# A change to a kernel

A Trainium2 kernel in Tile. Each change is traced through the code before it is run; then its result is given, and at the end why.

## The inputs

From the reference program:

~~~python
D_MODEL = 1024
BATCH = 1
SEQ = 2048
DEPTH = 1
CHUNK = 64
Q_BLOCK = 128
ATTN_WIDTH = D_MODEL // 2
ATTN_HEADS = 4
ATTN_SUB_DIM = ATTN_WIDTH // (2 * ATTN_HEADS)
ATTN_V_DIM = 2 * ATTN_SUB_DIM
SSM_WIDTH = D_MODEL // 2
SSM_GROUP = 16
SSM_GROUPS = SSM_WIDTH // SSM_GROUP
SSM_STATE = 64
REL_BUCKETS = 32
REL_MAX_DIST = 128
EPS = 1e-6
DT_MIN = 1e-3
DT_MAX = 1e-1
IN_SIZES = [ATTN_WIDTH, ATTN_WIDTH, ATTN_HEADS * ATTN_V_DIM, ATTN_WIDTH,
            SSM_WIDTH, SSM_WIDTH, 2 * D_MODEL]
IN_COLS = sum(IN_SIZES)
IN_SPLITS = [sum(IN_SIZES[:i + 1]) for i in range(len(IN_SIZES) - 1)]
kernel_name = "hybrid_diffattn_s5_gated_merge"
_first_inputs = setup_inputs
_narrow_inputs = setup_inputs
~~~

The reference program's inputs, by name, type and shape:

~~~text
x: float32 [1, 2048, 1024]
norm_gain: float32 [1, 1024]
w_in: float32 [1, 1024, 5120]
merge_gate_b: float32 [1, 2048]
q_norm_gain: float32 [1, 64]
k_norm_gain: float32 [1, 64]
lambda_q1: float32 [1, 64]
lambda_k1: float32 [1, 64]
lambda_q2: float32 [1, 64]
lambda_k2: float32 [1, 64]
diff_subln_gain: float32 [1, 128]
rel_bias_table: float32 [32, 4]
ssm_A_re: float32 [1, 32, 64]
ssm_A_im: float32 [1, 32, 64]
ssm_log_dt: float32 [1, 32]
ssm_B_re: float32 [1, 32, 64, 16]
ssm_B_im: float32 [1, 32, 64, 16]
ssm_C_re: float32 [1, 32, 16, 64]
ssm_C_im: float32 [1, 32, 16, 64]
ssm_D: float32 [1, 32, 16]
ssm_glu_w: float32 [1, 512, 512]
ssm_glu_b: float32 [1, 512]
proj_attn: float32 [1, 512, 1024]
proj_ssm: float32 [1, 512, 1024]
w_out: float32 [1, 1024, 1024]
~~~

## The kernel

This version passes the check below. Parts that the changes do not touch are left out, as marked.

~~~python
from contextlib import ExitStack
import concourse.bass as bass
import concourse.tile as tile
from concourse import mybir
F32 = mybir.dt.float32
F32R = mybir.dt.float32r
I32 = mybir.dt.int32
AF = mybir.ActivationFunctionType
ALU = mybir.AluOpType
AX = mybir.AxisListType
PSUM = bass.MemoryType.PSUM
DRAM = bass.MemoryType.DRAM
EPS = 1e-6
T = 2048
NTB = 4
TB = 512
def f(ap):
    return ap.bitcast(F32)
class K:
    pass
RINGS = {"S": 3, "T": 2, "F": 2, "e0": 3, "e1": 2, "at": 8}
ORDER = [list(range(8))] * 3 + [list(range(8))[::-1]]
TAIL = [3, 0, 1, 2]
def split3(nc, out, wh, wl, xh, xl, start, stop):
    nc.tensor.matmul(out, wh, xh, start=start, stop=False)
    nc.tensor.matmul(out, wh, xl, start=False, stop=False)
    nc.tensor.matmul(out, wl, xh, start=False, stop=stop)
def block_ones(nc, k, c, bo):
    nc.gpsimd.memset(bo, 0.0)
    for i in range(0, 128, 32):
        nc.gpsimd.memset(bo[i:i + 32, i:i + 32], 1.0 / 64)
    k.bones = c.tile([128, 128], F32R, name="bones")
    nc.vector.tensor_copy(k.bones, bo)
    nc.gpsimd.memset(bo, 1.0)
    nc.vector.tensor_copy(k.ones, bo)
def consts(tc, k, I):
    nc = tc.nc
    nc.scalar.preload_act_table_set("natural_log_exp_and_others")
    c = k.cp
    k.ident = c.tile([128, 128], F32, name="ident")
    k.ones = c.tile([128, 128], F32R, name="ones")
    with tc.tile_pool(name="c0", bufs=1, side="right", reuse_waits="tile") as c0:
        block_ones(nc, k, c, c0.tile([128, 128], F32, name="bo"))
    small = c.tile([128, 8 + 2 + 2 + 16 + 1 + 4], F32, name="small")
    nc.sync.dma_start(small, I["small"])
    k.gain = small[:, 0:8]
    k.qg = c.tile([128, 2], F32, name="qg")
    nc.vector.tensor_scalar(out=k.qg, in0=small[:, 8:10], scalar1=-0.125, scalar2=None, op0=ALU.mult)
    k.kg = small[:, 10:12]
    k.hmb = c.tile([128, 16], F32, name="hmb")
    nc.vector.tensor_scalar(out=k.hmb, in0=small[:, 12:28], scalar1=0.5, scalar2=None, op0=ALU.mult)
    k.sgain = c.tile([128, 1], F32, name="sgain")
    nc.vector.tensor_scalar(out=k.sgain, in0=small[:, 28:29], scalar1=0.8 * 128 ** 0.5, scalar2=None, op0=ALU.mult)
    k.mhalf = c.tile([128, 2], F32, name="mhalf")
    nc.gpsimd.memset(k.mhalf, -0.5)
    k.hglub = c.tile([128, 4], F32, name="hglub")
    nc.vector.tensor_scalar(out=k.hglub, in0=small[:, 29:33], scalar1=0.5, scalar2=None, op0=ALU.mult)
def scratch(tc, k):
    d = k.dp
    k.QT, k.KT = ([d.tile([2, 2, 2, 64, T], F32R, name=f"{n}{i}") for i in range(2)] for n in "QK")
    k.QS, k.KS = ([x[h // 2][h % 2] for h in range(4)] for x in (k.QT, k.KT))
    k.VT = [d.tile([2, 128, 16, 128], F32, name=f"VT{i}") for i in range(2)]
    k.VS = [k.VT[h // 2][h % 2] for h in range(4)]
    k.US = [d.tile([128, 8, 256], F32, name=f"US{i}") for i in range(4)]
    k.SA = [d.tile([128, T], F32, name=f"SA{i}") for i in range(4)]
    k.SG = [d.tile([128, T], F32, name=f"SG{i}") for i in range(4)]
    k.TM = [d.tile([128, T], F32, name=f"TM{i}") for i in range(16)]
def newton(nc, k, pool, t, w, out, c=1.0, tags=("n", "n"), bufs=2):
    y = pool.tile([128, w], F32, tag=tags[0], bufs=bufs, name="nw_y")
    a = pool.tile([128, w], F32, tag=tags[1], bufs=bufs, name="nw_a")
    nc.scalar.activation(out=y, in_=t, func=AF.Ln, scale=c ** -2)
    nc.scalar.activation(out=y, in_=y, func=AF.Exp, scale=-0.5)
    nc.vector.tensor_tensor(out=a, in0=y, in1=t, op=ALU.mult)
    nc.vector.scalar_tensor_tensor(out=a, in0=a, scalar=-0.5 * c ** -2, in1=y, op0=ALU.mult, op1=ALU.mult)
    nc.vector.scalar_tensor_tensor(out=out, in0=a, scalar=1.5, in1=y, op0=ALU.add, op1=ALU.mult)
def phase1(tc, k, I, mid):
    nc = tc.nc
    with ExitStack() as es:
        def pool(name, bufs, e=es, **kw):
            kw = kw or {"side": "right"}
            return e.enter_context(tc.tile_pool(name=name, bufs=bufs, reuse_waits="tile", **kw))
        rp, k.wp = pool("rp", 1), pool("wp", 1)
        pm = pool("pm", 6, space=PSUM)
        hh, hl = [None] * NTB, [None] * NTB
        for t in reversed(range(NTB)):
            hp = pool(f"hp{t}", 1)
            hh[t] = hp.tile([128, 8, TB], F32R, name=f"hh{t}")
            hl[t] = hp.tile([128, 8, TB], F32R, name=f"hl{t}")
        E = rp.tile([128, T], F32, name="E")
        rc = k.cp.tile([128, 16], F32, name="rc")
        BUFS = {"x": 4, "s": 2, "q": 2, "t": 2, "n": 2, "o": 2, "v": 2}
        W = {}
        def et(tag, name, dtype=F32):
            return k.ep.tile([128, TB], dtype, tag=tag, name=name, bufs=BUFS[tag])
        def load_w(g, eng=None):
            W[g] = []
            for i in range(4):
                if i % 2 == 0:
                    wh, wl = (k.wp.tile([128, 4, 256], F32R, tag="wl", bufs=4, name="w") for _ in range(2))
                    W[g].append((wh, wl))
                raw = k.wp.tile([128, 2, 256], F32, tag="wraw", bufs=3, name="wraw")
                o = slice(2 * (i % 2), 2 * (i % 2) + 2)
                nc.scalar.dma_start(raw, I["win"][g][:, 2 * i:2 * i + 2])
                if eng:
                    eng.tensor_copy(wh[:, o], raw)
                else:
                    nc.scalar.copy(wh[:, o], raw)
                (eng or nc.gpsimd).tensor_tensor(out=wl[:, o], in0=raw, in1=f(wh[:, o]), op=ALU.subtract)
                yield
        def load_w1(c, tag="wl"):
            it = steps_w1(c, tag)
            w = next(it)
            steps(it, 2)
            return w
        def steps_w1(c, tag, eng=None):
            w = wh, wl = [k.wp.tile([128, 8, 128], F32R, tag=tag, bufs=4, name="w1") for _ in range(2)]
            yield w
            for i in range(2):
                raw = k.wp.tile([128, 4, 128], F32, tag="wraw", bufs=3, name="wraw")
                o = slice(4 * i, 4 * i + 4)
                nc.scalar.dma_start(raw, I["win"][c // 2][:, o, 128 * (c % 2):128 * (c % 2) + 128])
                if eng:
                    eng.tensor_copy(wh[:, o], raw)
                else:
                    nc.scalar.copy(wh[:, o], raw)
                nc.vector.tensor_tensor(out=wl[:, o], in0=raw, in1=f(wh[:, o]), op=ALU.subtract)
                yield
        def wk(g, kk):
            return [w[:, kk % 4] for w in W[g][kk // 4]]
        def load_x(t):
            acc = et("t", "acc")
            xs = {}
            lag = 2
            def square(kk):
                sq = acc if kk == 0 else et("q", "sq")
                nc.scalar.activation(out=sq, in_=xs[kk], func=AF.Square)
                if kk:
                    nc.gpsimd.tensor_tensor(out=acc, in0=acc, in1=sq, op=ALU.add)
            for kk in range(8):
                xs[kk] = et("x", "xs")
                (nc.scalar if t else nc.sync).dma_start(xs[kk], I["xT"][kk * 128:(kk + 1) * 128, t * TB:(t + 1) * TB])
                gc = k.gain[:, kk:kk + 1]
                nc.scalar.activation(out=hh[t][:, kk], in_=xs[kk], func=AF.Copy, scale=gc)
                nc.vector.scalar_tensor_tensor(out=hl[t][:, kk], in0=xs[kk], scalar=gc, in1=f(hh[t][:, kk]),
                                               op0=ALU.mult, op1=ALU.subtract)
                if kk >= lag:
                    square(kk - lag)
                yield
            for kk in range(8 - lag, 8):
                square(kk)
            ms = k.pF.tile([128, TB], F32, tag="F", bufs=k.NF, name="msx")
            sh, sl = et("s", "sh", F32R), et("s", "sl", F32R)
            hilo(nc, sh, acc, sl)
            nc.tensor.matmul(ms, k.ones, sh, start=True, stop=False)
            nc.tensor.matmul(ms, k.ones, sl, start=False, stop=True)
            e, r = E[:, t * TB:(t + 1) * TB], rc[:, 4 * t:4 * t + 4]
            nc.vector.tensor_scalar(out=e, in0=ms, scalar1=EPS / 1024, scalar2=EPS * EPS, op0=ALU.mult, op1=ALU.add)
            sq = et("q", "sq")
            for b in range(4):
                o = slice(128 * b, 128 * b + 128)
                nc.vector.tensor_tensor_reduce(out=sq[:, o], in0=e[:, o], in1=k.ident, scale=1.0, scalar=0.0,
                                               op0=ALU.mult, op1=ALU.add, accum_out=r[:, b:b + 1])
            newton(nc, k, k.cp, r, 4, r, EPS ** 0.5, ("rc_y", "rc_a"), 1)
            yield
        def proj1(w, t, ps):
            for kk in range(8):
                split3(nc, ps, w[0][:, kk], w[1][:, kk], hh[t][:, kk], hl[t][:, kk], kk == 0, kk == 7)
        def qk(w, t, gcol, dst, between):
            ps, sq = [], []
            for i in range(2):
                ps.append(pm.tile([128, TB], F32, tag="pm", name="ps_qk"))
                proj1(w[i], t, ps[i])
                sq.append(et("q", "sq"))
                nc.scalar.activation(out=sq[i], in_=ps[i], func=AF.Square)
                between(i)
                if i == 0:
                    later()
            nc.vector.tensor_tensor(out=sq[0], in0=sq[0], in1=sq[1], op=ALU.add)
            sh, sl = et("s", "sh", F32R), et("s", "sl", F32R)
            hilo(nc, sh, sq[0], sl, nc.vector)
            pending.append(lambda: qk_norm(t, gcol, dst, ps, sh, sl))
        pending = []
        def later():
            if pending:
                pending.pop()()
        def qk_norm(t, gcol, dst, ps, sh, sl):
            ms = k.pF.tile([128, TB], F32, tag="F", bufs=k.NF, name="ms")
            nc.tensor.matmul(ms, k.bones, sh, start=True, stop=False)
            nc.tensor.matmul(ms, k.bones, sl, start=False, stop=True)
            tt = et("t", "tt")
            nc.vector.tensor_tensor(out=tt, in0=ms, in1=E[:, t * TB:(t + 1) * TB], op=ALU.add)
            newton(nc, k, k.ep, tt, TB, tt)
            ts = slice(t * TB, (t + 1) * TB)
            dst = dst.rearrange("h s l (i f) t -> i l (h s) f t", i=2)
            for i in range(2):
                q = et("t", "q") if i == 0 else tt
                nc.vector.scalar_tensor_tensor(out=q, in0=ps[i], scalar=gcol[:, i:i + 1], in1=tt, op0=ALU.mult, op1=ALU.mult)
                qh = et("o", "qh", F32R)
                hilo(nc, qh, q, eng=nc.vector)
                nc.sync.dma_start(f(dst[i, 0, :, :, ts]), f(qh))
                nc.sync.dma_start(f(dst[i, 1, :, :, ts]), q)
        def value(g, b):
            t, o = b // 4, (b % 4) * 128
            ps = pm.tile([128, 256], F32, tag="pm", name="ps_v")
            for kk in range(8):
                xh, xl = hh[t][:, kk, o:o + 128], hl[t][:, kk, o:o + 128]
                wh, wl = wk(g, kk)
                nc.tensor.matmul(ps, xh, wh, start=kk == 0, stop=False)
                nc.tensor.matmul(ps, xh, wl, start=False, stop=False)
                nc.tensor.matmul(ps, xl, wh, start=False, stop=kk == 7)
            v = k.ep.tile([128, 2, 128], F32, tag="v", bufs=BUFS["v"], name="v")
            nc.scalar.activation(out=v, in_=ps.rearrange("p (h d) -> p h d", h=2), func=AF.Copy, scale=rc[:, b:b + 1])
            nc.sync.dma_start(k.VT[g - 4][:, :, b].rearrange("h p d -> p h d"), v)
        def steps(it, n=1):
            for _ in range(n):
                next(it, None)
        with ExitStack() as e1:
            k.ep = pool("ep", 1, e1)
            x = load_x(0)
            w2 = [steps_w1(i, "wh", nc.vector) for i in range(2)]
# ... lines 221 to 225 left out
            nc.sync.dma_start(k.ident, I["ident"])
# ... lines 227 to 230 left out
            for g in range(2):
# ... lines 232 to 234 left out
                for t in range(NTB):
                    x = load_x(t + 1) if g == 0 and t + 1 < NTB else iter(())
                    n = (4, 0) if t == NTB - 1 else (2, 2)
                    b = iter(range(4 * t, 4 * t + 4))
                    def between(i):
                        for _ in range(n[i]):
                            steps(x, 2)
                            value(4 + g, next(b))
                        steps(x, 1 + 8 * i)
                    qk(w, t, k.qg, k.QT[g], between)
            for g in range(2, 4):
                w = [load_w1(2 * g + i, "wh") for i in range(2)]
                wu = [load_w1(12 + 2 * g + i) for i in range(2)]
                def state(i, t):
                    u = et("x", "u").rearrange("p (a c) -> p a c", a=8)
                    ps = pm.tile([128, TB], F32, tag="pm", name="ps_u")
                    proj1(wu[i], t, ps)
                    v = lambda x: x.rearrange("p (c a) -> p c a", a=8)
                    nc.vector.tensor_tensor(out=u[:, ::-1].rearrange("p a c -> p c a"), in0=v(ps), in1=v(R), op=ALU.mult)
                    nc.sync.dma_start(k.US[2 * (g - 2) + i][:, :, 64 * t:64 * t + 64], u)
                for t in range(NTB):
                    R = et("x", "R")
                    newton(nc, k, k.ep, E[:, t * TB:(t + 1) * TB], TB, R, EPS ** 0.5)
                    def between(i):
                        if t < NTB - 1:
                            state(i, t)
                        elif i:
                            state(0, t)
                            state(1, t)
                    qk(w, t, k.kg, k.KT[g - 2], between)
            later()
            R = E
            for t in range(NTB):
                s = E[:, t * TB:(t + 1) * TB]
                newton(nc, k, k.ep, s, TB, s, EPS ** 0.5)
        zt = lambda n: k.wp.tile([128, 2, TB], F32, tag="wh", bufs=4, name=n)
        pst = lambda: pm.tile([128, TB], F32, tag="pm", name="ps_p")
        mid()
        def gate(c, ts, w=None, ps=pst):
            w = w or load_w1(c, "wh" if c == cols[0] else "wl")
            for t in ts:
                if t == ts[0] or t % 2 == 0:
                    z, t0 = zt("z"), t
                p = ps()
                proj1(w, t, p)
                zi = z[:, t - t0]
                nc.vector.tensor_tensor(out=zi, in0=p, in1=R[:, t * TB:(t + 1) * TB], op=ALU.mult)
                if c < 24:
                    dst = k.SA[c - 12] if c < 16 else k.SG[c - 20]
                    nc.scalar.activation(out=zi, in_=zi, func=AF.Silu)
                else:
                    dst = k.TM[c - 24]
                    nc.scalar.activation(out=zi, in_=zi, func=AF.Tanh, scale=0.5, bias=k.hmb[:, c - 24:c - 23])
                if t == ts[-1] or t % 2:
                    nc.sync.dma_start(dst[:, t0 * TB:(t + 1) * TB], z[:, 0:t + 1 - t0])
            return w
        cols = (12, 13, 14, 15, 20, 21, 22, 23, *range(24, 40))
        for c in cols:
            gate(c, range(NTB))
def host(inp):
    import numpy as np
    A = np.ascontiguousarray
    w = inp["w_in"][0]
    col = lambda v: v.reshape(-1, 128).T
    half = lambda v: np.tile(v.reshape(2, 1, 32), (1, 4, 1)).reshape(2, 128).T
# ... lines 300 to 302 left out
    return {
        "xT": A(inp["x"][0].T),
        "win": A(w.transpose(2, 1, 0, 3)),
        "ident": np.eye(128, dtype=np.float32),
        "small": A(np.concatenate([col(inp["norm_gain"][0]), half(inp["q_norm_gain"][0]), half(inp["k_norm_gain"][0]),
                                   col(inp["merge_gate_b"][0]), inp["diff_subln_gain"][0][:, None],
                                   col(inp["ssm_glu_b"][0])], axis=1)),
    }
MAGIC = 12582912.0
NH = 4
NPAIR = 8
def tiny_exp(nc, pool, x, shape, out, pre):
    t = lambda n, d=F32: pool.tile(shape, d, tag=f"{pre}_{n}", bufs=1, name=f"{pre}_{n}")
# ... lines 316 to 327 left out
def attn_consts(tc, k, I, es):
    nc = tc.nc
    c = k.cp
    k.neglam = c.tile([128, 1], F32, name="neglam")
    p = es.enter_context(tc.tile_pool(name="ac", bufs=1, side="right", reuse_waits="tile"))
    lq = p.tile([128, 4, 64], F32, name="lq")
    nc.sync.dma_start(lq, I["lam"])
    pr = p.tile([128, 2, 64], F32, name="pr")
    nc.vector.tensor_tensor(out=pr, in0=lq[:, 0:4:2], in1=lq[:, 1:4:2], op=ALU.mult)
    s = p.tile([128, 2], F32, name="lsum")
    nc.vector.tensor_reduce(out=s, in_=pr, axis=AX.X, op=ALU.add)
    ex = p.tile([128, 2], F32, name="lex")
    tiny_exp(nc, p, s, [128, 2], ex, "le")
    d = p.tile([128, 1], F32, name="ld")
    nc.vector.tensor_tensor(out=d, in0=ex[:, 1:2], in1=ex[:, 0:1], op=ALU.subtract)
    nc.vector.tensor_scalar(out=k.neglam, in0=d, scalar1=-0.2, scalar2=None, op0=ALU.add)
    oh = p.tile([32, 384], F32, name="oh")
    nc.sync.dma_start(oh, I["onehot"])
    tab = p.tile([32, 4], F32, name="tab")
    nc.sync.dma_start(tab, I["table"])
    t15 = p.tile([128, 4], F32, name="t15")
    nc.sync.dma_start(t15, I["t15"])
    mask = p.tile([128, 256], F32, name="mask")
    nc.sync.dma_start(mask, I["mask"])
    ohr = p.tile([32, 384], F32R, name="ohr")
    nc.vector.tensor_copy(ohr, oh)
    tb = p.tile([32, 4, 128], F32, name="tb")
    nc.vector.tensor_copy(tb, tab.unsqueeze(2).to_broadcast([32, 4, 128]))
    tbh, tbl = (p.tile([32, 4, 128], F32R, name=f"tb{i}") for i in "hl")
    hilo(nc, tbh, tb, tbl, nc.vector)
    k.NB = []
    for h in range(NH):
        ps = k.pF.tile([128, 384], F32, tag="F", bufs=k.NF, name="ps_b")
        nc.tensor.matmul(ps, tbh[:, h], ohr, start=True, stop=False)
        nc.tensor.matmul(ps, tbl[:, h], ohr, start=False, stop=True)
        row = p.tile([128, 384], F32, tag="row", bufs=2, name="row")
        nc.vector.tensor_scalar(out=row, in0=ps, scalar1=t15[:, h:h + 1], scalar2=-1.0,
                                op0=ALU.subtract, op1=ALU.mult)
        dr = k.dp.tile([128 * 384], F32, name=f"skew{h}")
        nc.sync.dma_start(dr.rearrange("(p c) -> p c", c=384), row)
        nb = p.tile([128, 512], F32, tag="nb", bufs=2, name="nb")
        nc.gpsimd.memset(nb[:, 0:256], 0.0)
        near = p.tile([128, 256], F32, tag="near", bufs=2, name="near")
        nc.sync.dma_start(near, dr[127:127 + 128 * 383].rearrange("(p c) -> p c", c=383)[:, 0:256])
        nc.vector.tensor_tensor(out=nb[:, 256:512], in0=near, in1=mask, op=ALU.add)
        db = k.dp.tile([128, 512], F32, name=f"NB{h}")
        nc.sync.dma_start(db, nb)
        k.NB.append(db)
def chunks(n):
    m = (n + 3) // 4
    q, r = divmod(n, m)
    out, at = [], 0
    for i in range(m):
        w = q + (1 if i < r else 0)
        out.append((at, w))
        at += w
    return out
class Heads:
    def __init__(self, tc, k, es):
        self.nc, self.k, self.n = tc.nc, k, 0
        self.p = es.enter_context(tc.tile_pool(name="kq", bufs=1, reuse_waits="tile"))
        self.later = None
        self.q = {}
    def tile(self, shape, dtype, tag, i):
        n, first = PLACES[tag]
        return (self.p if i % n < first else self.later).tile(shape, dtype, tag=f"{tag}{i % n}", name=tag)
    def head(self, h):
        nc, k = self.nc, self.k
        self.nb = self.tile([128, 512], F32, "nb", h)
        nc.sync.dma_start(self.nb, k.NB[h])
        self.K, self.V = [], []
        for s in range(2):
            t = self.tile([128, T], F32R, "K", 2 * h + s)
            nc.sync.dma_start(f(t), f(k.KS[h][s]).rearrange("l f t -> (l f) t"))
            self.K.append(t)
        for i in range(2):
            t = self.tile([128, 8, 128], F32, "V", 2 * h + i)
            nc.sync.dma_start(t, k.VS[h][:, 8 * i:8 * i + 8])
            self.V.append(t)
    def load_q(self, h, j):
        nc, k = self.nc, self.k
        q = self.tile([128, 2, 2, 256], F32R, "Q", self.n)
        self.n += 1
        ts = slice(256 * j, 256 * j + 256)
        src = f(k.QS[h])
        nc.sync.dma_start(f(q[:, 0]), src[:, :, :, ts].rearrange("s l f t -> (l f) s t"))
        nc.sync.dma_start(f(q[0:64, 1]), src[:, 1, :, ts].rearrange("s f t -> f s t"))
        nc.sync.dma_start(f(q[64:128, 1]), src[:, 0, :, ts].rearrange("s f t -> f s t"))
        self.q[h, j] = q
PLACES = {"nb": (2, 1), "K": (3, 2), "V": (3, 2), "Q": (3, 1)}
def attention(tc, k, es, heads):
    nc = tc.nc
    pool = lambda name, **kw: es.enter_context(tc.tile_pool(name=name, bufs=1, reuse_waits="tile", **kw))
# ... lines 421 to 425 left out
    k.OA = [k.dp.tile([128, T], F32, name=f"OA{h}") for h in range(NH)]
    st = {}
    def softmax(h, j, b, Q, Kt, nb):
# ... lines 429 to 432 left out
        for s in range(2):
            mc = sp.tile([128, 4], F32, tag="mc", bufs=4, name="mc")
            et = ap.tile([128, T], F32, tag=f"e{s}", bufs=RINGS[f"e{s}"], name="e")[:, :128 * n]
            for i, (at, w) in enumerate(ch):
                W = 128 * w
                ps = pS.tile([128, 512], F32, tag="S", bufs=RINGS["S"], name="ps_s")[:, :W]
                ks = slice(128 * at, 128 * at + W)
                nc.tensor.matmul(ps, Q[:, 0, s, 128 * b:128 * b + 128], Kt[s][:, ks], start=True, stop=False)
                nc.tensor.matmul(ps, Q[:, 1, s, 128 * b:128 * b + 128], Kt[s][:, ks], start=False, stop=True)
                if i < m - 1:
                    nc.vector.tensor_scalar(out=et[:, ks], in0=ps, scalar1=0.0, scalar2=3e38, op0=ALU.add, op1=ALU.min,
                                            accum_out=mc[:, i:i + 1])
                else:
                    nc.vector.tensor_tensor_reduce(out=et[:, ks], in0=ps, in1=nb[:, 512 - W:], scale=1.0, scalar=3e38,
                                                   op0=ALU.add, op1=ALU.min, accum_out=mc[:, i:i + 1])
            mm = mc[:, 0:1]
            if m > 1:
                mm = sp.tile([128, 1], F32, tag="mm", bufs=4, name="mm")
                nc.vector.tensor_reduce(out=mm, in_=mc[:, 0:m], axis=AX.X, op=ALU.min)
            su = sp.tile([128, 1], F32, tag=f"su{s}", bufs=4, name="su")
            nc.scalar.activation(out=et, in_=et, func=AF.Exp, bias=mm, scale=-1.0, accum_out=su)
            e.append(et)
            sums.append(su)
        rs = sp.tile([128, 1], F32, tag="rs", bufs=3, name="rs")
        nc.vector.reciprocal(out=rs, in_=sums[1])
        cf = sp.tile([128, 1], F32, tag="cf", bufs=3, name="cf")
        nc.vector.scalar_tensor_tensor(out=cf, in0=sums[0], scalar=k.neglam, in1=rs, op0=ALU.mult, op1=ALU.mult)
        if b == 0:
            st["s2"] = sp.tile([128, 2], F32, tag="s2", bufs=3, name="s2")
# ... lines 462 to 464 left out
    def transposes(n, e, AT):
        for g in range((n + 3) // 4):
            w = min(4, n - 4 * g)
            pt = pT.tile([128, 4, 128], F32, tag="T", bufs=RINGS["T"], name="ps_t")
            for x in range(w):
                o = 128 * (4 * g + x)
                nc.tensor.transpose(pt[:, x], e[:, o:o + 128], k.ident)
            AT.append(ap.tile([128, 4, 128], F32, tag="at", bufs=RINGS["at"], name="at"))
            nc.scalar.copy(AT[g][:, :w], pt[:, :w])
    def pv(n, b, AT, Vt, pair):
        po = pO.tile([128, 128], F32, tag="O", name="ps_o")
        for x in range(n):
            nc.tensor.matmul(po, AT[x // 4][:, x % 4], Vt[x // 8][:, x % 8], start=x == 0, stop=x == n - 1)
        if b == 0:
            pair["o"] = ap.tile([128, 2, 128], F32, tag="oc", bufs=3, name="oc")
            pair["ss"] = sp.tile([128, 2], F32, tag="ss", bufs=3, name="ss")
        nc.scalar.copy(pair["o"][:, b], po)
        sq = ap.tile([128, 128], F32, tag="sq", bufs=2, name="sq")
        nc.scalar.activation(out=sq, in_=po, func=AF.Square, accum_out=pair["ss"][:, b:b + 1])
    def subln(h, j, pair):
        ts = slice(256 * j, 256 * j + 256)
        g = lambda name, d=F32: ap.tile([128, 256], d, tag=name, bufs=2, name=name)
# ... lines 487 to 489 left out
        t = sp.tile([128, 2], F32, tag="nt", bufs=2, name="nt")
        y = sp.tile([128, 2], F32, tag="ny", bufs=2, name="ny")
        a = sp.tile([128, 2], F32, tag="na", bufs=2, name="na")
# ... lines 493 to 498 left out
        pb = pT.tile([128, 2, 128], F32, tag="T", bufs=RINGS["T"], name="ps_r")
        for b in range(2):
            nc.scalar.activation(out=o[:, b], in_=o[:, b], func=AF.Copy, scale=y[:, b:b + 1])
            nc.tensor.transpose(pb[:, b], o[:, b], k.ident)
        nc.vector.scalar_tensor_tensor(out=ga, in0=pb.rearrange("p b q -> p (b q)"), scalar=k.sgain, in1=ga,
                                       op0=ALU.mult, op1=ALU.mult)
# ... lines 505 to 507 left out
    for u, (h, j, b) in enumerate(units):
        if u and u % (2 * NPAIR) == 0:
            heads.head(h)
        if b == 0:
            if (h, j) not in heads.q:
                heads.load_q(h, j)
            Q = heads.q.pop((h, j))
# ... lines 515 to 518 left out
        AT = []
        queue.append((u + 1, lambda n=n, e=e, AT=AT: transposes(n, e, AT)))
        queue.append((u + 2, lambda n=n, b=b, AT=AT, V=heads.V, pair=pair: pv(n, b, AT, V, pair)))
        if b == 1:
            queue.append((u + 4, lambda h=h, j=j, pair=pair: subln(h, j, pair)))
        while queue and min(queue, key=lambda x: x[0])[0] <= u:
            i = min(range(len(queue)), key=lambda i: queue[i][0])
            queue.pop(i)[1]()
    for _, run in sorted(queue, key=lambda x: x[0]):
        run()
def bucket(rel):
    import numpy as np
    n = np.abs(rel)
    nf = np.maximum(n, 1).astype(np.float32)
    import math
    large = 8 + (np.log(nf / np.float32(8)) / np.float32(math.log(16)) * np.float32(8)).astype(np.int32)
    large = np.minimum(large, 15)
    return np.where(rel > 0, 16, 0) + np.where(n < 8, n, large)
def host_attn(inp):
    import numpy as np
    A = np.ascontiguousarray
# ... lines 540 to 549 left out
def sincos(nc, pool, th, shape, sin, cos, pre):
    t = lambda n: pool.tile(shape, F32, tag=f"{pre}_{n}", bufs=1, name=f"{pre}_{n}")
    v = nc.vector
    n, r, z, s, c, q, h, o, u = (t(x) for x in "n r z s c q h o u".split())
    stt, ts = v.scalar_tensor_tensor, v.tensor_scalar
    ts(out=n, in0=th, scalar1=0.63661977236758134, scalar2=MAGIC, op0=ALU.mult, op1=ALU.add)
    ts(out=n, in0=n, scalar1=-MAGIC, scalar2=None, op0=ALU.add)
# ... lines 557 to 560 left out
    ts(out=s, in0=z, scalar1=-1.9515295891e-4, scalar2=None, op0=ALU.mult)
# ... lines 562 to 564 left out
    ts(out=c, in0=z, scalar1=2.443315711809948e-5, scalar2=None, op0=ALU.mult)
    for a in (-1.388731625493765e-3, 4.166664568298827e-2, -0.5):
        stt(out=c, in0=c, scalar=a, in1=z, op0=ALU.add, op1=ALU.mult)
    ts(out=c, in0=c, scalar1=1.0, scalar2=None, op0=ALU.add)
    ts(out=q, in0=n, scalar1=0.25, scalar2=-0.375, op0=ALU.mult, op1=ALU.add)
    ts(out=q, in0=q, scalar1=MAGIC, scalar2=None, op0=ALU.add)
    ts(out=q, in0=q, scalar1=-MAGIC, scalar2=None, op0=ALU.add)
    stt(out=q, in0=q, scalar=-4.0, in1=n, op0=ALU.mult, op1=ALU.add)
    ts(out=h, in0=q, scalar1=1.5, scalar2=None, op0=ALU.is_ge)
    stt(out=o, in0=h, scalar=-2.0, in1=q, op0=ALU.mult, op1=ALU.add)
    ts(out=h, in0=h, scalar1=-2.0, scalar2=1.0, op0=ALU.mult, op1=ALU.add)
    ts(out=u, in0=o, scalar1=-1.0, scalar2=1.0, op0=ALU.mult, op1=ALU.add)
# ... lines 577 to 582 left out
    tt(out=r, in0=o, in1=s, op=ALU.mult)
    tt(out=z, in0=z, in1=r, op=ALU.subtract)
    tt(out=cos, in0=z, in1=h, op=ALU.mult)
def cmul(eng, ore, oim, are, aim, bre, bim, t1, t2, neg_im=False):
    tt = lambda o, a, b, op: eng.tensor_tensor(out=o, in0=a, in1=b, op=op)
    tt(t1, aim, bim, ALU.mult)
    tt(t2, are, bre, ALU.mult)
    tt(ore, t2, t1, ALU.subtract)
    tt(t1, aim, bre, ALU.mult)
    tt(t2, are, bim, ALU.mult)
    if neg_im:
        eng.tensor_scalar(out=t1, in0=t1, scalar1=-1.0, scalar2=0.0, op0=ALU.mult, op1=ALU.add)
        tt(oim, t1, t2, ALU.subtract)
    else:
        tt(oim, t1, t2, ALU.add)
def ssm_prep(tc, k, I, es):
    nc = tc.nc
    v, g = nc.vector, nc.gpsimd
    k.sc = sc = es.enter_context(tc.tile_pool(name="sc", bufs=1, reuse_waits="tile"))
    yield from ssm_matrices(tc, k, I, sc)
def ssm_matrices(tc, k, I, sc):
    nc = tc.nc
    v, g = nc.vector, nc.gpsimd
    k.LS = sc.tile([128, 2, 16, 16], F32, name="LS")
    k.L = [sc.tile([128, 16, 16], F32, name="L"), k.LS[:, 1]]
    k.CD = k.dp.tile([32, 2, 64, 144], F32, name="CD")
    k.BD = k.dp.tile([32, 2, 64, 16], F32, name="BD")
    k.WD = k.dp.tile([128, 32, 128], F32, name="WD")
    k.KD = k.dp.tile([16, 32, 256], F32, name="KD")
    with ExitStack() as e2:
        p = e2.enter_context(tc.tile_pool(name="sp1", bufs=1, reuse_waits="tile"))
        S = [128, 16]
        t = lambda n, s=S, g=None: p.tile(s, F32, tag=g or n, name=n)
# ... lines 616 to 630 left out
        P = [t(f"P{i}", [128, 9, 16]) for i in range(2)]
# ... lines 632 to 648 left out
        tt(w1, nr, aim, ALU.mult)
        tt(qim, qim, w1, ALU.subtract)
        tt(qim, qim, den, ALU.mult)
        bb = [t(f"bb{i}", [128, 16, 16]) for i in range(2)]
        big = [t(f"big{i}", [128, 288]) for i in range(2)]
        yield
        b16 = [b[:, :256].rearrange("p (a b) -> p a b", b=16) for b in big]
        ex = lambda a: a.unsqueeze(2).to_broadcast([128, 16, 16])
        cmul(v, bb[0], bb[1], ex(qre), ex(qim), Bre, Bim, *b16)
        for r in range(2):
            for x in range(2):
                nc.sync.dma_start(k.BD.rearrange("(a x) r p h -> x r p a h", x=2)[x, r], bb[r][64 * x:64 * x + 64])
        def powers(T_, at, n, by):
            w = [b[:, :n * 16].rearrange("p (a b) -> p a b", b=16) for b in big]
            o = slice(at, at + n)
            i = slice(at - by, at - by + n)
            m = [x[:, by].unsqueeze(1).to_broadcast([128, n, 16]) for x in T_]
            cmul(v, T_[0][:, o], T_[1][:, o], T_[0][:, i], T_[1][:, i], m[0], m[1], *w)
        yield
# ... lines 668 to 670 left out
        L = [x.rearrange("p a b -> p b a") for x in k.L]
        for i in range(2):
            v.tensor_copy(L[i][:, 0], P[i][:, 8])
        for n in (1, 2, 4, 8):
            w = [b[:, :n * 16].rearrange("p (a b) -> p a b", b=16) for b in big]
            m = [x[:, n - 1].unsqueeze(1).to_broadcast([128, n, 16]) for x in L]
            cmul(v, L[0][:, n:2 * n], L[1][:, n:2 * n], L[0][:, 0:n], L[1][:, 0:n], m[0], m[1], *w)
        v.tensor_scalar(out=k.LS[:, 0], in0=k.L[1], scalar1=-1.0, scalar2=None, op0=ALU.mult)
# ... lines 679 to 682 left out
        w = [b.rearrange("p (a j h) -> p a j h", a=2, j=9) for b in big]
        cc = [x.unsqueeze(2).to_broadcast([128, 16, 9, 16]) for x in (Cre, Cim)]
        pj = [x.rearrange("p j a -> p a j").unsqueeze(3).to_broadcast([128, 16, 9, 16]) for x in P]
        for a in range(0, 16, 2):
            s = slice(a, a + 2)
            out = [p.tile([128, 2, 9, 16], F32, tag=f"cp{i}", name=f"cp{i}") for i in range(2)]
            cmul(g, out[0], out[1], cc[0][:, s], cc[1][:, s], pj[0][:, s], pj[1][:, s], w[0], w[1], neg_im=True)
            for r in range(2):
                for x in range(2):
# ... lines 692 to 694 left out
        w = [b[:, :256].rearrange("p (a j h) -> p a j h", a=2, j=8) for b in big]
        cc = [x.unsqueeze(2).to_broadcast([128, 16, 8, 16]) for x in bb]
        for q in range(0, 16, 2):
            out = [p.tile([128, 2, 8, 16], F32, tag=f"cp{i}", name=f"wn{i}") for i in range(2)]
            s = slice(q, q + 2)
            cmul(v, out[0], out[1], cc[0][:, s], cc[1][:, s], pj[0][:, s, 0:8], pj[1][:, s, 0:8], w[0], w[1])
            ps = k.pF.tile([128, 2, 2, 2, 64], F32, tag="F", bufs=k.NF, name="ps_w")
            for y in range(2):
                for r in range(2):
                    nc.tensor.transpose(ps[:, y, r].rearrange("p x q -> p (x q)"),
                                        out[r][:, y].rearrange("p j h -> p (j h)"), k.ident)
            wi = p.tile([128, 2, 2, 2, 64], F32, tag="wi", name="wi")
            for y in range(2):
# ... lines 708 to 712 left out
    with ExitStack() as e2:
        with tc.tile_pool(name="sp4", bufs=1, reuse_waits="tile") as p2:
            dd = p2.tile([16, 32], F32, name="dd")
            nc.sync.dma_start(dd, I["ssm_d"])
            kz = [p2.tile([16, 4, 256], F32, name="kz")]
            g.memset(kz[0][:, :, 0:128], 0.0)
            for a in range(8):
                gs = slice(4 * a, 4 * a + 4)
                bs = p2.tile([128, 4, 16], F32, tag="bs", bufs=2, name="bs")
                nc.sync.dma_start(bs, k.BD[gs].rearrange("g r p h -> (r p) g h"))
                cc = p2.tile([128, 4, 128], F32, tag="cc", bufs=2, name="cc")
                nc.sync.dma_start(cc, k.CD[gs, :, :, 0:128].rearrange("g r p m -> (r p) g m"))
                ps = k.pF.tile([128, 4, 128], F32, tag="F", bufs=k.NF, name="ps_k")
                for i in range(4):
                    nc.tensor.matmul(ps[0:16, i], bs[:, i], cc[:, i], start=True, stop=True)
                z = kz[0]
                nc.scalar.copy(z[:, :, 128:256], ps[0:16])
                for i in range(4):
                    v.scalar_tensor_tensor(out=z[:, i, 128:144], in0=k.ident[0:16, 0:16], scalar=dd[:, 4 * a + i:4 * a + i + 1],
                                           in1=z[:, i, 128:144], op0=ALU.mult, op1=ALU.add)
                nc.sync.dma_start(k.KD[:, gs], z)
def hilo(nc, hi, x, lo=None, eng=None):
    nc.scalar.copy(hi, x if x.dtype == F32 else f(x))
    src = x if x.dtype == F32 else f(x)
    (eng or nc.gpsimd).tensor_tensor(out=x if lo is None else lo, in0=src, in1=f(hi), op=ALU.subtract)
def ssm_states(tc, k):
    nc = tc.nc
    k.XD = k.dp.tile([32, 2, 64, 256], F32, name="XD")
    with ExitStack() as es:
        p = es.enter_context(tc.tile_pool(name="ss", bufs=1, side="right", reuse_waits="tile"))
        for q in range(4):
            ssm_scan(nc, k, p, q, nc.vector)
def ssm_scan(nc, k, p, q, eng):
    a0 = 4 * q
    V = p.tile([128, 2, 4, 257], F32, tag="V", bufs=2, name="V")
    nc.gpsimd.memset(V[:, :, :, 0:1], 0.0)
    for a in range(4):
        u = p.tile([128, 2, 256], F32R, tag="u", bufs=2, name="u")
        uh = p.tile([128, 2, 256], F32R, tag="uh", bufs=1, name="uh")
        load_u(nc, k, u, a0 + a)
        hilo(nc, uh, u, eng=nc.vector)
        w = p.tile([128, 2, 128], F32R, tag="w", bufs=2, name="w")
        wh = p.tile([128, 2, 128], F32R, tag="wh", bufs=1, name="wh")
        nc.sync.dma_start(f(w), k.WD[:, 2 * (a0 + a):2 * (a0 + a) + 2])
        hilo(nc, wh, w, eng=nc.vector)
        ps = k.pF.tile([128, 2, 256], F32, tag="F", bufs=k.NF, name="ps_v")
        for i in range(2):
            split3(nc, ps[:, i], wh[:, i], w[:, i], uh[:, i], u[:, i], True, True)
        for r in range(2):
            for x in range(2):
                nc.scalar.copy(V[64 * x:64 * x + 64, r, a, 1:257], ps[64 * r:64 * r + 64, x])
    X = V[:, :, :, 1:257].rearrange("p r a (s b) -> p r a s b", b=16)
    L, LS = k.L[0][:, a0:a0 + 4], k.LS[:, :, a0:a0 + 4]
    t = [p.tile([128, 450], F32, tag=f"t{i}", bufs=1, name=f"t{i}") for i in range(2)]
    tt = lambda o, a, b, op: eng.tensor_tensor(out=o, in0=a, in1=b, op=op)
    def add_mul(xo, xi, xs, m, ms, w):
        tt(w[0], xi, m, ALU.mult)
        tt(w[1], xs, ms, ALU.mult)
        tt(w[0], w[0], w[1], ALU.add)
        tt(xo, xo, w[0], ALU.add)
    S = [128, 2, 4, 16]
    w = [x[:, :128].rearrange("p (r a s) -> p r a s", r=2, s=16) for x in t]
    m = L[:, :, 0:1].unsqueeze(1).to_broadcast(S), LS[:, :, :, 0:1].to_broadcast(S)
    for b in range(1, 16):
        add_mul(X[:, :, :, :, b], X[:, :, :, :, b - 1], X[:, ::-1, :, :, b - 1], *m, w)
    w = [x[:, :8].rearrange("p (r a) -> p r a", r=2) for x in t]
    m = L[:, :, 15].unsqueeze(1).to_broadcast([128, 2, 4]), LS[:, :, :, 15]
    for s in range(1, 16):
        add_mul(X[:, :, :, s, 15], X[:, :, :, s - 1, 15], X[:, ::-1, :, s - 1, 15], *m, w)
    S = [128, 2, 15, 15]
    w = [x.rearrange("p (r s b) -> p r s b", s=15, b=15) for x in t]
    for a in range(4):
        m = L[:, a, 0:15].unsqueeze(1).unsqueeze(1).to_broadcast(S), LS[:, :, a, 0:15].unsqueeze(2).to_broadcast(S)
        add_mul(X[:, :, a, 1:16, 0:15], X[:, :, a, 0:15, 15:16].to_broadcast(S),
                X[:, ::-1, a, 0:15, 15:16].to_broadcast(S), *m, w)
# ... lines 788 to 791 left out
def rows16(x, a):
    q = 16 * (a % 8)
    return x[a // 8][q:q + 16].rearrange("h t c -> t h c")
def load_u(nc, k, u, a):
    for i in range(2):
        nc.sync.dma_start(f(u[:, i]), rows16(k.US, 2 * a + i))
def ssm_out(tc, k, p):
    nc = tc.nc
    k.GD = [k.dp.tile([128, 8, 256], F32, name=f"GD{i}") for i in range(4)]
    tl = lambda n, s, d=F32R, b=2: p.tile(s, d, tag=n, bufs=b, name=n)
    for a in range(16):
# ... lines 803 to 806 left out
        x, xh = tl("x", [128, 2, 256]), tl("xh", [128, 2, 256], b=1)
        nc.sync.dma_start(f(x), k.XD[gs].rearrange("g r p c -> (r p) g c"))
        hilo(nc, xh, x, eng=nc.vector)
# ... lines 810 to 817 left out
        ps = k.pF.tile([128, 2, 256], F32, tag="F", bufs=k.NF, name="ps_y")
# ... lines 819 to 829 left out
def load_split(nc, pool, src, shape, name, eng=None, bufs=1, rpool=None):
    lo = pool.tile(shape, F32R, name=f"{name}_lo")
    hi = pool.tile(shape, F32R, name=f"{name}_hi")
    for i in range(shape[1]):
        raw = (rpool or pool).tile([128, shape[2]], F32, tag="raw", bufs=bufs, name="raw")
        nc.sync.dma_start(raw, src[:, i])
        hilo(nc, hi[:, i], raw, lo[:, i], eng)
    return hi, lo
def glu(tc, k, I):
    nc = tc.nc
    k.OS = [k.dp.tile([128, T], F32, name=f"OS{h}") for h in range(4)]
    with ExitStack() as es:
        p = es.enter_context(tc.tile_pool(name="gl", bufs=1, side="right", reuse_waits="tile"))
        wh, wl = load_split(nc, p, I["glu_w"], [128, 4, 512], "gw")
        tl = lambda n, d=F32, b=1: p.tile([128, 512], d, tag=n, bufs=b, name=n)
        for tb in range(NTB):
# ... lines 846 to 853 left out
            for i in range(4):
                ps = k.pF.tile([128, 512], F32, tag="F", bufs=k.NF, name="ps_g")
# ... lines 856 to 866 left out
def proj_ssm(tc, k, I):
    nc = tc.nc
    k.MS = [k.dp.tile([128, T], F32, name=f"MS{m}") for m in range(8)]
    with ExitStack() as es:
        p = es.enter_context(tc.tile_pool(name="ps", bufs=1, side="right", reuse_waits="tile"))
        wh, wl = load_split(nc, p, I["proj_ssm"], [128, 4, 1024], "pw")
        for tb in range(NTB):
            ts = slice(512 * tb, 512 * tb + 512)
            oh, ol = (p.tile([128, 4, 512], F32R, tag=f"os{i}", bufs=1, name=f"os{i}") for i in range(2))
# ... lines 876 to 880 left out
            for m in range(8):
                ps = k.pF.tile([128, 512], F32, tag="F", bufs=k.NF, name="ps_p")
# ... lines 883 to 885 left out
                t = p.tile([128, 512], F32, tag="t", bufs=2, name="t")
# ... lines 887 to 889 left out
class Tail:
    def __init__(self, tc, k, I, out, wa):
        self.nc, self.k, self.I, self.out, self.wa = tc.nc, k, I, out, wa
        self.wo, self.oa, self.mm = {}, {}, {}
    def sl(self, tb):
        return slice(512 * tb, 512 * tb + 512)
    def load_wo(self, o, place):
        nc, h = self.nc, self.k.heads
        raw = h.tile([128, 8, 128], F32, "Q", h.n)
        h.n += 1
        w = place([128, 2, 8, 128], F32R)
        nc.sync.dma_start(raw, self.I["w_out"][o])
        hilo(nc, w[:, 0], raw, w[:, 1], nc.vector)
        self.wo[o] = [(w[:, 0, x], w[:, 1, x]) for x in range(8)]
    def load_oa(self, tb, place):
        nc = self.nc
        self.oa[tb] = []
        for h in range(NH):
            hi, lo = (place(h, i) for i in range(2))
            nc.sync.dma_start(f(lo), self.k.OA[h][:, self.sl(tb)])
            hilo(nc, hi, lo, eng=nc.vector)
            self.oa[tb].append((hi, lo))
        self.mm[tb] = []
# ... lines 913 to 925 left out
    def wout(self, tb, o, ps, x):
        nc = self.nc
        cs = slice(128 * o, 128 * o + 128)
        nc.sync.dma_start(x, self.I["xT"][cs, self.sl(tb)])
        for m in range(8):
            split3(nc, ps, *self.wo[o][m], *self.mm[tb][m], m == 0, m == 7)
        nc.vector.scalar_tensor_tensor(out=x, in0=ps, scalar=0.5, in1=x, op0=ALU.mult, op1=ALU.add)
        nc.sync.dma_start(self.out[cs, self.sl(tb)], x)
    def first(self, tc, tb, pm):
        k = self.k
        p = lambda tag, dtype: k.so.tile([128, 512], dtype, tag=tag, bufs=2, name=tag)
        lo = k.heads.tile([128, 4, 512], F32R, "K", 2 * NH)
        self.load_oa(tb, lambda h, i: lo[:, h] if i else p("ux"[h // 2], F32R))
        for m in range(8):
            ps = k.pF.tile([128, 512], F32, tag="F", bufs=k.NF, name="ps_a")
            self.pa(tb, m, ps, p("y", F32), p("z", F32), pm)
    def rest(self, tc, order, pm, es):
        k, h = self.k, self.k.heads
        place = [("u", 2), ("u", 2), ("x", 2), ("x", 2), ("y", 2), ("y", 2), ("z", 2), ("z", 2), ("uh", 1), ("xh", 1)]
        def pm2(m):
            if m < 5:
                return [k.so.tile([128, 512], F32R, tag=g, bufs=n, name="mm") for g, n in place[2 * m:2 * m + 2]]
            h.n += 1
            t = h.tile([128, 2, 512], F32R, "Q", h.n - 1)
            return t[:, 0], t[:, 1]
        pms = [pm, pm2]
        e = lambda s: lambda sh, d: k.ap.tile(sh, d, tag=f"e{s}", bufs=RINGS[f"e{s}"], name="wo")
        K = lambda i: lambda sh, d: h.tile(sh, d, "K", 2 * NH + i)
        wplace = [K(1), e(0), e(1), e(0), e(1), e(0), K(2), K(3)]
        nv, nx_ = 2 * NH, NH
        at = lambda h, i: k.ap.tile([128, 512], F32R, tag="at", bufs=RINGS["at"], name="oa")
        for i, tb in enumerate(order):
# ... lines 958 to 965 left out
            for o in range(8):
                ps = k.pS.tile([128, 512], F32, tag="S", bufs=RINGS["S"], name="ps_o")
                self.wout(tb, o, ps, h.tile([128, 512], F32, "nb", nx_))
                nx_ += 1
                if nx is not None:
                    ps = k.pF.tile([128, 512], F32, tag="F", bufs=k.NF, name="ps_a")
                    ts = h.tile([128, 2, 512], F32, "V", nv)
                    nv += 1
                    self.pa(nx, o, ps, ts[:, 0], ts[:, 1], pms[(i + 1) % 2])
def host_rest(inp):
    import numpy as np
    A = np.ascontiguousarray
# ... lines 978 to 989 left out
def build(tc, I, out, dbg=None):
    k = K()
    nc = tc.nc
    with ExitStack() as es0:
        k.dp = es0.enter_context(tc.tile_pool(name="dp", bufs=1, space=DRAM))
        k.cp = es0.enter_context(tc.tile_pool(name="cp", bufs=1))
# ... lines 996 to 998 left out
        k.pF = es0.enter_context(tc.tile_pool(name="pF", bufs=k.NF, space=PSUM, reuse_waits="tile"))
        def mid():
            with ExitStack() as e2:
                for _ in ssm_prep(tc, k, I, e2):
                    pass
                ssm_states(tc, k)
            with ExitStack() as e2:
                attn_consts(tc, k, I, e2)
            k.so = es0.enter_context(tc.tile_pool(name="so", bufs=1, reuse_waits="tile"))
            ssm_out(tc, k, k.so)
# ... lines 1009 to 1013 left out
        k.pS = es4.enter_context(tc.tile_pool(name="pS", bufs=RINGS["S"], space=PSUM, side="right", reuse_waits="tile"))
        with es4, ExitStack() as es:
# ... lines 1016 to 1018 left out
            pr = lambda n: es.enter_context(tc.tile_pool(name=n, bufs=1, side="right", reuse_waits="tile"))
            p = pr("pa")
            with tc.tile_pool(name="par", bufs=1, side="right", reuse_waits="tile") as rp:
# ... lines 1022 to 1024 left out
            def pm(m):
                t = p.tile([128, 2, 512], F32R, tag=f"m{m}", name="mm")
                return t[:, 0], t[:, 1]
# ... lines 1028 to 1031 left out
def all_inputs(inp):
    return {**host(inp), **host_attn(inp), **host_rest(inp)}
def kernel(**inputs):
# ... lines 1035 to 1039 left out
    I = {name: nc.dram_tensor(name, a.shape, mybir.dt.from_np(a.dtype), kind="ExternalInput").ap()
         for name, a in arrays.items()}
    out = nc.dram_tensor("out_0_dram", (1024, T), F32, kind="ExternalOutput").ap()
# ... lines 1043 to 1047 left out
~~~

## The check

Each version is built for the chip and then run in the instruction-level simulator with its race detector on. The run must end, and the outputs must be finite and agree with the reference within bounds. A version can fail by a data race, a semaphore race, a deadlock, NaN or inf, wrong values, a read of memory that it has not written, or a refusal by the build. The simulator fills memory that was never written with NaN and refuses most reads of bytes that still belong to an earlier tile. Tile gives a tile its slot at its first write; tiles of one tag take their slots in the order in which the code first writes them, while other ready work may be reordered; a deadlock over slots is found when the kernel is built.

## Change 1, to the kernel above

~~~diff
--- before.py
+++ after.py
@@ -32,13 +32,13 @@
     k.bones = c.tile([128, 128], F32R, name="bones")
     nc.vector.tensor_copy(k.bones, bo)
     nc.gpsimd.memset(bo, 1.0)
-    nc.vector.tensor_copy(k.ones, bo)
+    nc.vector.tensor_copy(k.ones, bo[:, 0:32])
 def consts(tc, k, I):
     nc = tc.nc
     nc.scalar.preload_act_table_set("natural_log_exp_and_others")
     c = k.cp
     k.ident = c.tile([128, 128], F32, name="ident")
-    k.ones = c.tile([128, 128], F32R, name="ones")
+    k.ones = c.tile([128, 32], F32R, name="ones")
     with tc.tile_pool(name="c0", bufs=1, side="right", reuse_waits="tile") as c0:
         block_ones(nc, k, c, c0.tile([128, 128], F32, name="bo"))
     small = c.tile([128, 8 + 2 + 2 + 16 + 1 + 4], F32, name="small")
@@ -88,7 +88,7 @@
             hl[t] = hp.tile([128, 8, TB], F32R, name=f"hl{t}")
         E = rp.tile([128, T], F32, name="E")
         rc = k.cp.tile([128, 16], F32, name="rc")
-        BUFS = {"x": 4, "s": 2, "q": 2, "t": 2, "n": 2, "o": 2, "v": 2}
+        BUFS = {"x": 4, "s": 2, "q": 2, "t": 3, "n": 2, "o": 2, "v": 2}
         W = {}
         def et(tag, name, dtype=F32):
             return k.ep.tile([128, TB], dtype, tag=tag, name=name, bufs=BUFS[tag])
@@ -100,7 +100,7 @@
                     W[g].append((wh, wl))
                 raw = k.wp.tile([128, 2, 256], F32, tag="wraw", bufs=3, name="wraw")
                 o = slice(2 * (i % 2), 2 * (i % 2) + 2)
-                nc.scalar.dma_start(raw, I["win"][g][:, 2 * i:2 * i + 2])
+                nc.sync.dma_start(raw, I["win"][g][:, 2 * i:2 * i + 2])
                 if eng:
                     eng.tensor_copy(wh[:, o], raw)
                 else:
@@ -118,7 +118,7 @@
             for i in range(2):
                 raw = k.wp.tile([128, 4, 128], F32, tag="wraw", bufs=3, name="wraw")
                 o = slice(4 * i, 4 * i + 4)
-                nc.scalar.dma_start(raw, I["win"][c // 2][:, o, 128 * (c % 2):128 * (c % 2) + 128])
+                nc.sync.dma_start(raw, I["win"][c // 2][:, o, 128 * (c % 2):128 * (c % 2) + 128])
                 if eng:
                     eng.tensor_copy(wh[:, o], raw)
                 else:
@@ -138,7 +138,7 @@
                     nc.gpsimd.tensor_tensor(out=acc, in0=acc, in1=sq, op=ALU.add)
             for kk in range(8):
                 xs[kk] = et("x", "xs")
-                (nc.scalar if t else nc.sync).dma_start(xs[kk], I["xT"][kk * 128:(kk + 1) * 128, t * TB:(t + 1) * TB])
+                nc.sync.dma_start(xs[kk], I["xT"][kk * 128:(kk + 1) * 128, t * TB:(t + 1) * TB])
                 gc = k.gain[:, kk:kk + 1]
                 nc.scalar.activation(out=hh[t][:, kk], in_=xs[kk], func=AF.Copy, scale=gc)
                 nc.vector.scalar_tensor_tensor(out=hl[t][:, kk], in0=xs[kk], scalar=gc, in1=f(hh[t][:, kk]),
@@ -151,8 +151,8 @@
             ms = k.pF.tile([128, TB], F32, tag="F", bufs=k.NF, name="msx")
             sh, sl = et("s", "sh", F32R), et("s", "sl", F32R)
             hilo(nc, sh, acc, sl)
-            nc.tensor.matmul(ms, k.ones, sh, start=True, stop=False)
-            nc.tensor.matmul(ms, k.ones, sl, start=False, stop=True)
+            nc.tensor.matmul(ms, k.ones[:, 0:1].to_broadcast([128, 128]), sh, start=True, stop=False)
+            nc.tensor.matmul(ms, k.ones[:, 0:1].to_broadcast([128, 128]), sl, start=False, stop=True)
             e, r = E[:, t * TB:(t + 1) * TB], rc[:, 4 * t:4 * t + 4]
             nc.vector.tensor_scalar(out=e, in0=ms, scalar1=EPS / 1024, scalar2=EPS * EPS, op0=ALU.mult, op1=ALU.add)
             sq = et("q", "sq")
@@ -165,16 +165,19 @@
         def proj1(w, t, ps):
             for kk in range(8):
                 split3(nc, ps, w[0][:, kk], w[1][:, kk], hh[t][:, kk], hl[t][:, kk], kk == 0, kk == 7)
-        def qk(w, t, gcol, dst, between):
+        def qk(w, t, gcol, dst, between, last=0):
             ps, sq = [], []
             for i in range(2):
                 ps.append(pm.tile([128, TB], F32, tag="pm", name="ps_qk"))
                 proj1(w[i], t, ps[i])
                 sq.append(et("q", "sq"))
                 nc.scalar.activation(out=sq[i], in_=ps[i], func=AF.Square)
-                between(i)
                 if i == 0:
+                    between(i)
+                if i == last:
                     later()
+                if i:
+                    between(i)
             nc.vector.tensor_tensor(out=sq[0], in0=sq[0], in1=sq[1], op=ALU.add)
             sh, sl = et("s", "sh", F32R), et("s", "sl", F32R)
             hilo(nc, sh, sq[0], sl, nc.vector)
@@ -197,8 +200,8 @@
                 nc.vector.scalar_tensor_tensor(out=q, in0=ps[i], scalar=gcol[:, i:i + 1], in1=tt, op0=ALU.mult, op1=ALU.mult)
                 qh = et("o", "qh", F32R)
                 hilo(nc, qh, q, eng=nc.vector)
-                nc.sync.dma_start(f(dst[i, 0, :, :, ts]), f(qh))
-                nc.sync.dma_start(f(dst[i, 1, :, :, ts]), q)
+                nc.scalar.dma_start(f(dst[i, 0, :, :, ts]), f(qh))
+                nc.scalar.dma_start(f(dst[i, 1, :, :, ts]), q)
         def value(g, b):
             t, o = b // 4, (b % 4) * 128
             ps = pm.tile([128, 256], F32, tag="pm", name="ps_v")
@@ -210,7 +213,7 @@
                 nc.tensor.matmul(ps, xl, wh, start=False, stop=kk == 7)
             v = k.ep.tile([128, 2, 128], F32, tag="v", bufs=BUFS["v"], name="v")
             nc.scalar.activation(out=v, in_=ps.rearrange("p (h d) -> p h d", h=2), func=AF.Copy, scale=rc[:, b:b + 1])
-            nc.sync.dma_start(k.VT[g - 4][:, :, b].rearrange("h p d -> p h d"), v)
+            nc.scalar.dma_start(k.VT[g - 4][:, :, b].rearrange("h p d -> p h d"), v)
         def steps(it, n=1):
             for _ in range(n):
                 next(it, None)
@@ -234,14 +237,14 @@
                     steps(load_w(5), 4)
                 for t in range(NTB):
                     x = load_x(t + 1) if g == 0 and t + 1 < NTB else iter(())
-                    n = (4, 0) if t == NTB - 1 else (2, 2)
+                    n = (4, 0) if t == NTB - 1 else (0, 4) if g and not t else (2, 2)
                     b = iter(range(4 * t, 4 * t + 4))
                     def between(i):
                         for _ in range(n[i]):
                             steps(x, 2)
                             value(4 + g, next(b))
                         steps(x, 1 + 8 * i)
-                    qk(w, t, k.qg, k.QT[g], between)
+                    qk(w, t, k.qg, k.QT[g], between, int(n[0] == 0))
             for g in range(2, 4):
                 w = [load_w1(2 * g + i, "wh") for i in range(2)]
                 wu = [load_w1(12 + 2 * g + i) for i in range(2)]
@@ -251,7 +254,7 @@
                     proj1(wu[i], t, ps)
                     v = lambda x: x.rearrange("p (c a) -> p c a", a=8)
                     nc.vector.tensor_tensor(out=u[:, ::-1].rearrange("p a c -> p c a"), in0=v(ps), in1=v(R), op=ALU.mult)
-                    nc.sync.dma_start(k.US[2 * (g - 2) + i][:, :, 64 * t:64 * t + 64], u)
+                    nc.scalar.dma_start(k.US[2 * (g - 2) + i][:, :, 64 * t:64 * t + 64], u)
                 for t in range(NTB):
                     R = et("x", "R")
                     newton(nc, k, k.ep, E[:, t * TB:(t + 1) * TB], TB, R, EPS ** 0.5)
@@ -286,7 +289,7 @@
                     dst = k.TM[c - 24]
                     nc.scalar.activation(out=zi, in_=zi, func=AF.Tanh, scale=0.5, bias=k.hmb[:, c - 24:c - 23])
                 if t == ts[-1] or t % 2:
-                    nc.sync.dma_start(dst[:, t0 * TB:(t + 1) * TB], z[:, 0:t + 1 - t0])
+                    nc.scalar.dma_start(dst[:, t0 * TB:(t + 1) * TB], z[:, 0:t + 1 - t0])
             return w
         cols = (12, 13, 14, 15, 20, 21, 22, 23, *range(24, 40))
         for c in cols:
~~~

### Trace

1. The hunks in order.
- `block_ones`/`consts`: `k.ones` becomes [128, 32] F32R, written from `bo[:, 0:32]`.
- `BUFS["t"]`: 2 to 3, one more [128, 512] fp32 slot in `ep`.
- `load_w`, `steps_w1`, `load_x`: loads of `wraw`, and of `xs` for t above 0, go from the scalar queue to sync.
- Both `ms` matmuls in `load_x` take `k.ones[:, 0:1].to_broadcast([128, 128])` as stationary operand.
- `qk` gains `last=0`; `later()` runs at `i == last`, after `between(0)` or before `between(1)`.
- `qk_norm`, `value`, `state`, `gate`: stores go from sync to scalar.
- Q loop: `n` is (0, 4) for g=1, t=0, and `int(n[0] == 0)` is passed as `last`.

2. Who writes the bytes of the new `k.ones`? `nc.gpsimd.memset(bo, 1.0)` fills all of `bo`, then `nc.vector.tensor_copy(k.ones, bo[:, 0:32])` copies [128, 32] to [128, 32]. The second memset waits for the `bones` copy because Tile tracks the reuse of `bo`. Column 0 is therefore 1.0 on all 128 partitions. The `c0` pool closes afterwards, and its release depends on that copy.

3. Is the broadcast operand legal and equal in value? The stationary operand is [128 partitions, 128 columns] with element step 0; dim 0 still steps one row, as the Trainium skill requires of a compute operand on its SBUF page. All 128 columns read column 0, which is 1.0, so the product is the same sum over partitions in every output row. The TensorE page gives a step range from -1,023 to 1,024 for its fast weight load, and 0 lies in it. The dtype is still F32R on both sides, and `sh`, `sl` are unchanged. The first matmul keeps `start=True`, the second `stop=True`, into one 2 KiB bank of tag "F". The value is unchanged.

4. Does a different reader of `k.ones` expect 128 columns? In the printed lines only `load_x` reads it; `qk_norm` reads `k.bones`, still [128, 128]. Parts of `subln`, `glu`, `ssm_out` and others are left out and are not guessed at.

5. Does the extra `t` slot fit? During Q and K in phase 1, per partition:
- `hh`, `hl`: 8 × 16,384 = 131,072.
- `E`: 8,192.
- `wp`: "wl" 4 × 4,096, "wh" 4 × 4,096, "wraw" 3 × 2,048 = 38,912.
- `ep`: x 4, s 2, q 2, t 3, n 2, o 2 = 15 × 2,048 = 30,720, plus v 2 × 1,024 = 2,048.
These sum to 210,944. The constants in `cp`, each rounded up to 32 bytes: ident 512, bones 512, ones 128, small 160, qg 32, hmb 64, sgain 32, mhalf 32, hglub 32, rc 64, rc_y 32, rc_a 32 = 1,632. The total is 212,576. About 212,800 bytes are usable, so about 200 bytes remain. `neglam` comes in `mid()`, but from `cp`, which is open here too: it adds 32. The shortening of `ones` saves 384 bytes. The margin is thin, and lines 221 to 234 and 996 to 998 are partly unseen, but the printed tiles fit.

6. Does the third slot of "t" alter any lifetime wrongly? At g=0, t=0 the live ones are `acc` of the next `load_x`, then `tt` and `q` of a pending `qk_norm`. Three tiles now have three slots, where earlier one had to await a release. Within the tag, the extra slot only removes waits for a slot; its space is counted in step 5.

7. Run the Q loop for `n` and `last`. g=0: t=0, 1, 2 give (2, 2), `last` 0; t=3 gives (4, 0), `last` 0. g=1: t=0 gives (0, 4), `last` 1; t=1, 2 give (2, 2); t=3 gives (4, 0). With `last` 0 the order is square, `between(0)`, `later()`, then square, `between(1)`, exactly the earlier order. K calls use the default 0. Every t still calls `value` four times, so `next(b)` does not run out: at g=1, t=0 `between(0)` calls none and `between(1)` takes b = 0 to 3. All of `VT[1]` is written.

8. Can g=1, t=0 jam PSUM? Pending from g=0, t=3 holds two "pm" tiles. `ps[0]` and `ps[1]` of the new call make four of six. `later()` is traced before the four `value` tiles, so its reads of the old pair come next and two free slots stay available besides. Each `value` tile is released by its own activation. The old pair's release depends on `qk_norm`, whose matmuls use `ms` of tag "F", not "pm". No wait circles back.

9. Can the SBUF tags jam there? Pending holds both "s" slots (`sh`, `sl`). Between the pending append and `later()`, the new call takes only two "q" slots; its own `sh`, `sl` follow `later()`. `load_x`, the other user of "s", is `iter(())` for g=1. At g=0, t=0 to 2, `load_x` takes 5 steps in `between(0)`, and its final `sh`, `sl` arise in `between(1)`, after `later()`. "n" and "o" are used only inside `later()`. This tag order is acyclic.

10. Is the pending call run exactly once? `later` pops one lambda; at g=1, t=0 the pop happens at i=1, before the new append at the end of `qk`. The list never holds two. The bound `ps, sh, sl` are those of the earlier call, and `dst` is bound as a lambda default through call arguments, so g=0's `QT[0]` is still written.

11. Weights for the delayed `value(5, b)`: W[5] takes four "wl" tiles. All sixteen `value(4, …)` calls precede it, the last four in t=3's `between(0)`. The next "wl" users, `wu` for g=2, come after g=1 ends with its last `value`. Delaying reads inside t=0 leaves those bounds alone.

12. Do the moved DMAs lose an order? Loads on sync: each `wraw` or `xs` slot reuse waits on its readers by Tile's semaphores, not on queue order. Stores on scalar: `qh` is written by a ScalarE copy and the store is issued from the same sequencer; same-engine issue is not completion, as the DMA page warns for neighbouring work, but Tile emits the dependency wait. `q` and `u` come from VectorE, `v` and `z` from ScalarE; all are tile accesses Tile tracks. DRAM tiles `QT`, `KT`, `VT`, `US`, `SA`, `SG` and `TM` are tracked too, so later reads on sync wait for full completion. Both queues are hardware DGE, with no cast: `f(...)` makes both sides F32.

13. Could a store at the head of the scalar queue block an activation it needs? The `q` store waits for the VectorE subtraction, which waits for the earlier ScalarE copy to `qh`. The `u` store waits for VectorE on `ps` and `R`; `R` comes from earlier ScalarE work. These waits for data point to work already traced, so the queue likely drains.

14. Weighing: no hunk yields a finding. The riskiest access is the step-0 read of `k.ones`, closed by `nc.vector.tensor_copy(k.ones, bo[:, 0:32])` and by its unchanged dim 0. The thinnest count is the spare of step 5, about 200 bytes. The forecast is that this version will pass, with a refusal for space or for the operand as the remaining risk.

Verdict before the run: it passes the check (chance of passing: 86 in 100).

### Result

The version passed the check. It also gave the right result on a Trainium2 chip.

## Why change 1 passed

A near version produced NaN or inf:

~~~text
NonfiniteError: TM0_107 has 65536 nan elements, 100%
~~~

From that version to this one (the hunks that bear on the fault; 11 others are left out):

~~~diff
--- before.py
+++ after.py
@@ -130,20 +130,28 @@
         def load_x(t):
             acc = et("t", "acc")
-            for kk in range(8):
-                x = f(hl[t][kk])
-                gc = k.gain[:, kk:kk + 1]
-                nc.scalar.activation(out=hh[t][:, kk], in_=x, func=AF.Copy, scale=gc)
+            xs = {}
+            lag = 2
+            def square(kk):
                 sq = acc if kk == 0 else et("q", "sq")
-                nc.scalar.activation(out=sq, in_=x, func=AF.Square)
-                nc.vector.scalar_tensor_tensor(out=hl[t][kk], in0=x, scalar=gc, in1=f(hh[t][:, kk]),
-                                               op0=ALU.mult, op1=ALU.subtract)
+                nc.scalar.activation(out=sq, in_=xs[kk], func=AF.Square)
                 if kk:
                     nc.gpsimd.tensor_tensor(out=acc, in0=acc, in1=sq, op=ALU.add)
+            for kk in range(8):
+                xs[kk] = et("x", "xs")
+                nc.sync.dma_start(xs[kk], I["xT"][kk * 128:(kk + 1) * 128, t * TB:(t + 1) * TB])
+                gc = k.gain[:, kk:kk + 1]
+                nc.scalar.activation(out=hh[t][:, kk], in_=xs[kk], func=AF.Copy, scale=gc)
+                nc.vector.scalar_tensor_tensor(out=hl[t][:, kk], in0=xs[kk], scalar=gc, in1=f(hh[t][:, kk]),
+                                               op0=ALU.mult, op1=ALU.subtract)
+                if kk >= lag:
+                    square(kk - lag)
                 yield
+            for kk in range(8 - lag, 8):
+                square(kk)
             ms = k.pF.tile([128, TB], F32, tag="F", bufs=k.NF, name="msx")
             sh, sl = et("s", "sh", F32R), et("s", "sl", F32R)
             hilo(nc, sh, acc, sl)
-            nc.tensor.matmul(ms, k.ones, sh, start=True, stop=False)
-            nc.tensor.matmul(ms, k.ones, sl, start=False, stop=True)
+            nc.tensor.matmul(ms, k.ones[:, 0:1].to_broadcast([128, 128]), sh, start=True, stop=False)
+            nc.tensor.matmul(ms, k.ones[:, 0:1].to_broadcast([128, 128]), sl, start=False, stop=True)
             e, r = E[:, t * TB:(t + 1) * TB], rc[:, 4 * t:4 * t + 4]
             nc.vector.tensor_scalar(out=e, in0=ms, scalar1=EPS / 1024, scalar2=EPS * EPS, op0=ALU.mult, op1=ALU.add)
@@ -216,9 +220,4 @@
         with ExitStack() as e1:
             k.ep = pool("ep", 1, e1)
-            for t in range(NTB):
-                if t == 1:
-                    nc.sync.dma_start(k.ident, I["ident"])
-                for kk in range(8):
-                    nc.sync.dma_start(f(hl[t][kk]), k.TM[kk][:, t * TB:(t + 1) * TB])
             x = load_x(0)
             w2 = [steps_w1(i, "wh", nc.vector) for i in range(2)]
~~~

The place that could break most easily is the origin of the activations. `load_x` must fill `xs[kk]` with program input before anything is squared or scaled. The line that does so is `nc.sync.dma_start(xs[kk], I["xT"][kk * 128:(kk + 1) * 128, t * TB:(t + 1) * TB])`; the change only moves its issuing queue to sync for t above 0.

The near version has no such load in its printed `load_x`. It fills the tiles ahead with `nc.sync.dma_start(f(hl[t][kk]), k.TM[kk][:, t * TB:(t + 1) * TB])`. `k.TM` is DRAM scratch, and its only printed writer is `gate` for c from 24, which runs after all of the Q and K work. One such read covers 128 × 512 = 65536 elements, exactly the count in "TM0_107 has 65536 nan elements, 100%", and kk = 0 gives TM0. The rule comes from the check: memory never written holds NaN.

The other risks close in the code. Column 0 of `k.ones` is 1.0 on every partition. `between` still takes four `value` calls per t. `later()` still runs before the next append, and Tile orders the moved stores by tracked dependencies.

The trace in hindsight. The change kept `I["xT"]` as source; steps 2, 3, 7, 10 and 12 close its own risks.

Step 6, "At g=0, t=0 the live ones are", is false about "a pending `qk_norm`": `pending` is empty there, and the first one runs at t=1.

Step 10, "`dst` is bound as a lambda default", is false: the lambda has no defaults and closes over that call's own locals.

Step 13, "`R` comes from earlier ScalarE work", is false: `newton` writes `out` last with `nc.vector.scalar_tensor_tensor`.

Step 5 recounts to 212,576 bytes, 212,608 with `neglam`, with about 200 spare. The pass settles its space doubt and the step-0 operand of step 3, on the chip too. Step 9, "used only inside `later()`", holds for "n" only in the Q loop: in the K loop `newton` for `R` takes "n" too. Step 11 rests partly on left-out lines: the diff prints `steps(load_w(5), 4)` just before the t loop, but not the condition it stands under.

To carry over. When loads are moved between queues or restructured, check for each load that its DRAM source is a program input or scratch already written at that point; here scratch whose writer comes later in the program supplied NaN.
